# A change to a kernel

A Trainium2 kernel in Tile. Each change is traced through the code before it is run; then its result is given, and at the end why.

## The inputs

From the reference program:

~~~python
D_MODEL = 1024
BATCH = 1
SEQ = 256
DEPTH = 2
MLA_HEADS = 4
MLA_NOPE = 128
MLA_ROPE = 64
MLA_V = 128
MLA_Q_RANK = 384
MLA_KV_RANK = 256
ROPE_THETA = 10000.0
DIFF_HEADS = 4
DIFF_QK = 64
DIFF_V = 2 * DIFF_QK
MIX_WIDTH = MLA_HEADS * MLA_V + DIFF_HEADS * DIFF_V
IN_SIZES = (MLA_Q_RANK, MLA_KV_RANK, MLA_ROPE,
            DIFF_HEADS * 2 * DIFF_QK, DIFF_HEADS * 2 * DIFF_QK, DIFF_HEADS * DIFF_V)
IN_COLS = MLA_Q_RANK + MLA_KV_RANK + MLA_ROPE + 3 * DIFF_HEADS * 2 * DIFF_QK
NUM_BUCKETS = 32
MAX_DISTANCE = 128
D_FF_DENSE = 2816
N_EXPERTS = 8
TOP_K = 2
D_FF_EXPERT = 3584
N_DENSE = (DEPTH + 1) // 2
N_MOE = DEPTH // 2
DN_ALPHA = (2 * DEPTH) ** 0.25
DN_BETA = (8 * DEPTH) ** -0.25
BLOCK_Q = 128
PLE_DIM = 256
N_EVEN = (DEPTH + 1) // 2
N_ODD = DEPTH // 2
RG_WIDTH = 512
RG_BLOCKS = 8
RG_BLOCK = RG_WIDTH // RG_BLOCKS
RG_CONV = 4
RG_C = 8.0
ML_HEADS = 4
ML_HEAD_DIM = 128
ML_WIDTH = ML_HEADS * ML_HEAD_DIM
ML_CONV = 4
ML_CHUNK = 64
AT_HEADS = 16
def setup_inputs(seed=0):
    out = dict(first_inputs(seed))
    for name, value in second_inputs(seed + 1).items():
        if name != "x":
            out[name + "_2"] = value
    return out
def setup_inputs(seed=0):
    import zlib
    import numpy as np
    out = dict(_drawn_inputs(seed))
    spreads = {}
    factors = {'mla_q_norm': 8.0,
     'mla_kv_norm': 8.0,
     'diff_lambda': 2.745,
     'diff_norm': 6.262,
     'norm_ple_2': 5.795,
     'rg_b_a_2': 8.0,
     'rg_b_x_2': 8.0,
     'ml_conv_b_2': 7.6,
     'at_q_norm_2': 8.0,
     'at_k_norm_2': 8.0,
     'at_sinks_2': 52.279,
     'ff_conv_b_2': 4.494}
    for name, (base, spread) in spreads.items():
        noise = np.random.default_rng([zlib.crc32(name.encode()), seed]).standard_normal(out[name].shape)
        drawn = base * np.exp(spread * noise) if base else spread * noise
        out[name] = __import__('jax').numpy.asarray(drawn.astype(out[name].dtype))
    for name, factor in factors.items():
        out[name] = (out[name] * factor).astype(out[name].dtype)
    return out
~~~

## The kernel

This version passes the check below. Parts that the changes do not touch are left out, as marked.

~~~python
import heapq
import math
from contextlib import ExitStack
import concourse.bass as bass
import concourse.tile as tile
from concourse import mybir
from concourse._compat import with_exitstack
F32 = mybir.dt.float32
F32R = mybir.dt.float32r
I32 = mybir.dt.int32
AF = mybir.ActivationFunctionType
ALU = mybir.AluOpType
AX = mybir.AxisListType
ADD, SUB, MUL, MAX = ALU.add, ALU.subtract, ALU.mult, ALU.max
P = 128
D = 1024
KD = D // P
S = 256
NT = S // P
DN_ALPHA = 4.0 ** 0.25
LAMBDA_INIT = [0.8 - 0.6 * math.exp(-0.3 * l) for l in range(2)]
C_COLS = 704
CW = 352
FF_DENSE = 2816
FF_EXP = 3584
LAST_PIECES = ((0, 512), (512, 256), (768, 256))
DOWN_LAG = 1
N_EXP = 8
NEG = -1e30
# ... lines 30 to 36 stand in the diff
    at = 0
    for name, n in (("ident", 128), ("mask", 256), ("band", 256), ("uincl", 128), ("ustrict", 128),
                    ("sstrict", 128), ("ones", 128), ("iota", 256), ("ropetm", 128), ("tri", 128),
                    ("invf", 32)):
        CST[name] = (at, at + n)
        at += n
    return at
CST_COLS = _cst_layout()
PP = {}
def _pp_layout():
    at = 0
    for name, n in (("dnorm", 2), ("hy_b", 16), ("cv_w", 48), ("cv_b", 12), ("rg_ba", 4), ("rg_bx", 4),
                    ("rg_lam", 4), ("ml_n", 4), ("ff_w", 144), ("ff_b", 48)):
        PP[name] = (at, at + n)
        at += n
    return at
PP_COLS = _pp_layout()
ROWS = ["ln1_g0", "ln1_b0", "ln2_g0", "ln2_b0", "ln1_g1", "ln1_b1", "ln2_g1", "ln2_b1",
        "mix0", "ffn0", "ple0", "mix1", "ffn1", "ple1", "c0", "c1", "hyvo", "misc"]
class Ops:
    def __init__(self, nc, tc, sb, psum, wpack, rows):
        self.nc, self.tc, self.sb, self.psum = nc, tc, sb, psum
        self.wpack, self.rows = wpack, rows
        self.at = 0
        self.ahead, self.parts, self.ready, self.behind = [], [], [], []
        self.early = {}
        self.clock, self.seq, self.pending = 0, 0, []
    def later(self, n, fn, *args):
        self.seq += 1
        heapq.heappush(self.pending, (self.clock + n, self.seq, fn, args))
    def tick(self):
        self.clock += 1
        while self.pending and self.pending[0][0] <= self.clock:
            _, _, fn, args = heapq.heappop(self.pending)
            fn(*args)
    def drain(self):
        while self.pending:
            self.clock = max(self.clock, self.pending[0][0])
            _, _, fn, args = heapq.heappop(self.pending)
            fn(*args)
    def prefetch(self, n, F, h=1024):
        for _ in range(n):
            self.ahead.append(self._load(F, h))
    def _load(self, F, h):
        src = self.wpack[self.at:self.at + P * F].rearrange("(p f) -> p f", p=P)
        self.at += P * F
        if self.at - P * F in self.early:
            return self.early.pop(self.at - P * F)
        parts = []
        for c in range(0, F, h):
            t = self.sb.tile([P, 1024], F32, tag="raw", name="raw", bufs=RAW_BUFS)
            w = min(h, F - c)
            self.nc.sync.dma_start(t[:, :w], src[:, c:c + w])
            parts.append(t[:, :w])
        return parts
    def prefetch_early(self, at, blocks, wide=False):
        for b in blocks:
            a0 = at + b * P * 2048
            src = self.wpack[a0:a0 + P * 2048].rearrange("(p f) -> p f", p=P)
            w = 1024 if wide else 512
            tiles = [(self.xtile if wide else self.slot)(name="early") for _ in range(2048 // w)]
            for j, t in enumerate(tiles):
                self.nc.sync.dma_start(t, src[:, j * w:(j + 1) * w])
            self.early[a0] = tiles if wide else [Row(tiles[0:2]), Row(tiles[2:4])]
    def split(self, src, hi, lo):
        ins = self.nc.scalar.copy(hi, src)
        self.nc.vector.tensor_tensor(lo, src, hi.bitcast(F32), op=SUB)
        return ins
    def wsplit(self, raw):
        n = raw.shape[-1]
        hi = self.sb.tile([P, 1024], F32R, tag="wh", name="wh", bufs=W_BUFS)
        lo = self.sb.tile([P, 1024], F32R, tag="wl", name="wl", bufs=W_BUFS)
        self.behind = [(ins, k - 1) for ins, k in self.behind if k]
        with ExitStack() as st:
            for ins, _ in self.behind:
                st.enter_context(self.tc.issue_after(ins))
            for c, w, part in raw.pieces() if isinstance(raw, Row) else [(0, n, raw)]:
                self.split(part, hi[:, c:c + w], lo[:, c:c + w])
        return hi[:, :n], lo[:, :n]
    def _split_next(self, F, n):
# ... lines 117 to 125 left out
    def hold(self, ins, count):
        self.behind.append((ins.ins, count))
# ... lines 128 to 133 left out
    def slot(self, dt=F32, name="s"):
        return self.sb.tile([P, 512], dt, tag="s", name=name, bufs=S_BUFS)
    def xtile(self, dt=F32, name="x"):
        return self.sb.tile([P, D], dt, tag="x", name=name, bufs=X_BUFS)
    def piece(self, name, c0, n):
        t = self.slot(name="row_" + name)
        i = ROWS.index(name)
        src = self.rows[i:i + 1, c0:c0 + n]
        self.nc.gpsimd.dma_start(t[:, :n], bass.AP(tensor=src.tensor, offset=src.offset, ap=[[0, P], [1, n]]))
        return t[:, :n]
    def row(self, name):
        return [self.piece(name, c, 512) for c in (0, 512)]
    def small(self, n, name="sm", dt=F32):
        return self.sb.tile([P, 32], dt, tag="sm", name=name, bufs=SM_BUFS)[:, :n]
# ... lines 148 to 177 left out
    def to_xT(self, y, t, X, ident):
        nc = self.nc
        c = slice(t * P, (t + 1) * P)
        for g in range(2):
# ... lines 182 to 184 left out
            for h in range(2):
                p3 = pt[:, h * S:(h + 1) * S].rearrange("p (k q) -> p k q", k=2)
                self.split(p3, X.hi[2 * g + h][:, :, c], X.lo[2 * g + h][:, :, c])
    def gemm(self, lhs, parts, nt, head=0, mid=None, skew=0):
        seq = []
        for banks, ks, first, last, w, done in parts:
            kh = 1024 // w
            for i in range(0, len(ks), 2 * kh):
                grp = ks[i:i + 2 * kh]
                for j in range(0, len(grp), kh):
                    kk = grp[j:j + kh]
                    seq.append((banks, kk, w, len(grp) * w, kh * w, first, last, done if kk[-1] == ks[-1] else None))
        held = []
        N = len(seq)
        def emit(items, ts):
            for t in ts:
                for (banks, kk, w, _, _, first, last, _), hi, lo in items:
                    for j, k in enumerate(kk):
                        lh, ll = lhs(k, t)
                        self.mm3(banks[t][:, :w], lh, ll, hi[:, j * w:(j + 1) * w], lo[:, j * w:(j + 1) * w],
                                 k == first, k == last)
        for i, s in enumerate(seq):
            held.append((s, *self.half(s[3], s[4])))
            if i < head:
                if i == head - 1:
                    emit(held, [0])
                    if mid:
                        mid()
                    emit(held, range(1, nt))
                    held = []
            elif i < N - skew:
                emit(held, range(nt))
                held = []
            elif i == N - 1:
                emit(held, [0])
                emit(held, range(1, nt))
            if s[-1]:
                s[-1]()
            self.tick()
    def banks(self, nt=NT):
        return [self.ps("pg") for _ in range(nt)]
    def gemm_cm(self, hi, lo, K, X, out):
        for k in range(K):
            self.mm3(out, hi[:, k * P:(k + 1) * P], lo[:, k * P:(k + 1) * P], X.Hk(k), X.Lk(k), k == 0, k == K - 1)
class Row:
    def __init__(self, tiles):
        self.tiles = tiles
        self.shape = (P, 512 * len(tiles))
    def pieces(self):
        return [(512 * i, 512, t) for i, t in enumerate(self.tiles)]
class XT:
    def __init__(self, tiles):
        self.hi, self.lo = tiles[:4], tiles[4:]
    def Hk(self, k):
        return self.hi[k // 2][:, k % 2, :]
    def Lk(self, k):
        return self.lo[k // 2][:, k % 2, :]
    def __call__(self, k, t):
        c = slice(t * P, (t + 1) * P)
        return self.Hk(k)[:, c], self.Lk(k)[:, c]
class Pairs(XT):
    def __init__(self, hi, lo):
        self.hi, self.lo = ([s.rearrange("p (k s) -> p k s", k=2) for s in v] for v in (hi, lo))
@with_exitstack
def net_kernel(ctx, tc, a, out, taps=None, upto=99):
    nc = tc.nc
    v, act, pe = nc.vector, nc.scalar, nc.tensor
    sb = ctx.enter_context(tc.tile_pool(name="sb", bufs=1))
    psum = ctx.enter_context(tc.tile_pool(name="psum", bufs=1, space=bass.MemoryType.PSUM))
    dram = ctx.enter_context(tc.tile_pool(name="dram", bufs=1, space=bass.MemoryType.DRAM))
    o = Ops(nc, tc, sb, psum, a["wpack"], a["rows"])
    ALLK = list(range(KD))
    tsl = lambda t: slice(t * P, (t + 1) * P)
    nsl = lambda n: slice(n * 512, (n + 1) * 512)
    hsl = lambda j: slice(j * S, (j + 1) * S)
    pair = lambda ap: ap.rearrange("p (j s) -> p j s", j=2)
    heads = lambda ap, n: ap.rearrange("p (h d) -> p h d", h=n)
    def tap(name, ap):
        if taps and name in taps:
            nc.gpsimd.dma_start(taps[name], ap)
# ... lines 265 to 274 stand in the diff
    pp = sb.tile([P, PP_COLS], F32, tag="pp", name="pp")
    nc.sync.dma_start(pp, a["pp"])
    C = {k: cst[:, u:w] for k, (u, w) in CST.items()}
    Q = {k: pp[:, u:w] for k, (u, w) in PP.items()}
    ident = C["ident"]
    x0 = [o.xtile(name=f"x_{t}") for t in range(NT)]
    bias = [o.slot(name="bias") for _ in range(2)]
    def load_x():
        for t in range(NT):
            nc.sync.dma_start(x0[t], a["x"][tsl(t), :])
    def bias_rows():
        oneh = o.slot(name="oneh")
        nc.sync.dma_start(oneh[:33, :384], a["oneh"])
        relb = o.small(4, "relb")
        v.memset(relb[32:33, :], NEG)
        nc.sync.dma_start(relb[:32, :], a["relb"])
        flip = o.slot(name="flip")
        nc.sync.dma_start(flip[:, :P], a["flip"])
        def product():
            pb = o.ps("pbias")
            pe.matmul(pb[:4, :384], relb[:33, :], oneh[:33, :384], start=True, stop=True)
            brow = o.slot(name="brow")
            v.tensor_copy(brow[:4, :384], pb[:4, :384])
            bdram = dram.tile([4, 384], F32, tag="bd", name="bdram")
            nc.gpsimd.dma_start(bdram, brow[:4, :384])
            bf = [o.slot(name="bf") for _ in range(2)]
            for g in range(2):
                nc.gpsimd.dma_start(pair(bf[g]), bass.AP(tensor=bdram.tensor, offset=bdram.offset + 768 * g,
                                                         ap=[[1, P], [384, 2], [1, S]]))
            o.later(11, finish, bf)
        def finish(bf):
            for g in range(2):
                pb = o.ps("pbias")
                pe.matmul(pb, flip[:, :P], bf[g], start=True, stop=True)
                v.tensor_scalar(bias[g], pb, 8.0, None, op0=MUL)
        o.later(2, product)
    class LayerNorm:
        def __init__(self, x, gname, bname):
            self.x, self.out, self.st = x, [None] * NT, [None] * NT
            self.G, self.B = o.row(gname), o.row(bname)
        def acc(self, t, n, bank):
            if self.out[t] is None:
                self.out[t], self.st[t] = o.xtile(name="r"), o.small(12, "bn")
            r = self.out[t][:, nsl(n)]
            v.scalar_tensor_tensor(r, self.x[t][:, nsl(n)], DN_ALPHA, bank, op0=MUL, op1=ADD)
            self.stat(t, n)
        def stat(self, t, n):
            v.bn_stats(self.st[t][:, n * 6:(n + 1) * 6], self.out[t][:, nsl(n)])
        def fin(self, t):
            r = self.out[t]
            mv = o.small(2, "mv")
            v.bn_aggr(mv, self.st[t])
            rstd = o.rsqrt(mv[:, 1:2], 1, 1e-5)
            for n in range(2):
                c = nsl(n)
                v.scalar_tensor_tensor(r[:, c], r[:, c], mv[:, 0:1], self.G[n], op0=SUB, op1=MUL)
                self.end = v.scalar_tensor_tensor(r[:, c], r[:, c], rstd, self.B[n], op0=MUL, op1=ADD)
            return r
    class RmsNorm:
        def __init__(self, x, gname, comb=None):
            self.x, self.out, self.ss, self.y = x, [None] * NT, [None] * NT, [None] * NT
            self.G = o.row(gname)
            self.comb = comb or (lambda dst, t, n, bank: v.tensor_tensor(dst, x[t][:, nsl(n)], bank, op=ADD))
        def acc(self, t, n, bank):
            if self.out[t] is None:
                self.out[t] = o.xtile(name="xn")
            self.comb(self.out[t][:, nsl(n)], t, n, bank)
            self.stat(t, n)
        def stat(self, t, n):
            if self.ss[t] is None:
                self.ss[t], self.y[t] = o.small(3, "rss"), o.xtile(name="rmy")
            act.activation(self.y[t][:, nsl(n)], self.out[t][:, nsl(n)], AF.Square, scale=1.0 / 32,
                           accum_out=self.ss[t][:, n:n + 1])
        def fin(self, t):
            y, ss = self.y[t], self.ss[t]
            v.tensor_tensor(ss[:, 2:3], ss[:, 0:1], ss[:, 1:2], op=ADD)
            rstd = o.rsqrt(ss[:, 2:3], 1, 1e-6)
            for n in range(2):
                c = nsl(n)
                self.end = v.scalar_tensor_tensor(y[:, c], self.out[t][:, c], rstd, self.G[n], op0=MUL, op1=MUL)
# ... lines 355 to 371 left out
            v.tensor_tensor(ss[:, 2:3], ss[:, 0:1], ss[:, 1:2], op=ADD)
            self.rstd[t] = o.rsqrt(ss[:, 2:3], 1, 1e-6)
    def boundary(norm, accs, nxt):
        X = o.new_xT("nT")
        if nxt:
            o.presplit(PRE, *nxt)
        accs(0)
        y0 = norm.fin(0)
        with tc.issue_after(norm.end.ins):
            o.to_xT(y0, 0, X, ident)
            accs(1)
            y1 = norm.fin(1)
        return X, lambda: o.to_xT(y1, 1, X, ident)
    def two_norms(r, names, nxt):
        X = o.new_xT("nT")
        G, B, G2 = (o.row(n) for n in names)
        y = [o.xtile(name="rmy") for _ in range(NT)]
        ends = []
        if nxt:
            o.presplit(2, *nxt)
        st, mv, ss = ([o.small(n, "tn") for _ in range(NT)] for n in (24, 2, 3))
        half = lambda t, n: r[t][:, nsl(n)]
        rs = [None] * NT
        def bn(t, i):
            v.bn_stats(st[t][:, i * 6:(i + 1) * 6], r[t][:, i * 256:(i + 1) * 256])
        def center(t):
            v.bn_aggr(mv[t], st[t])
            rs[t] = o.rsqrt(mv[t][:, 1:2], 1, 1e-5)
            for n in range(2):
                v.scalar_tensor_tensor(half(t, n), half(t, n), mv[t][:, 0:1], G[n], op0=SUB, op1=MUL)
        def layer(t):
            for n in range(2):
                v.scalar_tensor_tensor(half(t, n), half(t, n), rs[t], B[n], op0=MUL, op1=ADD)
                act.activation(y[t][:, nsl(n)], half(t, n), AF.Square, scale=1.0 / 32, accum_out=ss[t][:, n:n + 1])
        def rms(t):
            v.tensor_tensor(ss[t][:, 2:3], ss[t][:, 0:1], ss[t][:, 1:2], op=ADD)
            r2 = o.rsqrt(ss[t][:, 2:3], 1, 1e-6)
            for n in range(2):
                ins = v.scalar_tensor_tensor(y[t][:, nsl(n)], half(t, n), r2, G2[n], op0=MUL, op1=MUL)
            ends.append(ins)
        for i in range(3):
            for t in range(NT):
                bn(t, i)
        bn(0, 3)
        center(0)
        layer(0)
        rms(0)
        bn(1, 3)
        center(1)
        with tc.issue_after(ends[0].ins):
            o.to_xT(y[0], 0, X, ident)
            layer(1)
            rms(1)
        if nxt:
            o.hold(ends[1], W_BUFS)
        return X, lambda: o.to_xT(y[1], 1, X, ident)
    def proj(lhs, K, norm, nxt, mid=None):
        b = [o.banks(), o.banks()]
        ks = list(range(K))
        def first():
            for t in range(NT):
                o.later(2, norm.acc, t, 0, b[0][t])
        o.gemm(lhs, [(b[0], ks, 0, K - 1, 512, first), (b[1], ks, 0, K - 1, 512, None)], NT,
               head=HEAD if mid else 0, mid=mid, skew=SKEW)
        o.drain()
        return boundary(norm, lambda t: norm.acc(t, 1, b[1][t]), nxt)
    def proj_late(lhs, early, late, norm, nxt, before=None, end=None):
        b = [o.banks(), o.banks()]
        o.gemm(lhs, [(b[0], early, early[0], -1, 512, None), (b[1], early, early[0], -1, 512, None)], NT)
        o.drain()
        o.gemm(lhs, [(b[0], late, -1, late[-1], 512, None), (b[1], late, -1, late[-1], 512, None)], NT, skew=SKEW)
        if before:
            before()
        def accs(t):
            for n in range(2):
                norm.acc(t, n, b[n][t])
        return (end or boundary)(norm, accs, nxt)
    BIG = 3.0e38
    def exp_logits(e, ps, shift, scale, nmx, den, start=BIG):
        v.tensor_tensor_reduce(out=e, in0=ps, in1=shift, scale=scale, scalar=start, op0=ADD, op1=ALU.min, accum_out=nmx)
# ... lines 452 to 459 stand in the diff
            lt = o.slot(name="lamt")
            for j in range(2):
                u = 2 * j * 64
                v.tensor_tensor(lt[:, j * 64:(j + 1) * 64], lamr[:, u:u + 64], lamr[:, u + 64:u + 128], op=MUL)
                v.tensor_reduce(ls[:, j:j + 1], lt[:, j * 64:(j + 1) * 64], axis=AX.X, op=ADD)
            act.activation(ls[:, 2:4], ls[:, 0:2], AF.Exp)
            v.tensor_tensor(ls[:, 4:5], ls[:, 3:4], ls[:, 2:3], op=SUB)
            v.tensor_scalar(ls[:, 5:6], ls[:, 4:5], LAMBDA_INIT[l], None, op0=SUB)
            v.tensor_scalar(dng, Q["dnorm"][:, l:l + 1], 1.0 - LAMBDA_INIT[l], None, op0=MUL)
        neglam = ls[:, 5:6]
        cs = [o.xtile(name=f"c{t}") for t in range(NT)]
        ss = o.small(4, "css")
        for n in range(2):
            bc = o.banks()
            o.gemm(X, [(bc, ALLK, 0, KD - 1, CW, None)], NT, head=HEAD if n == 0 and mid else 0, mid=mid)
            def copy_c(n=n, bc=bc):
                for t in range(NT):
                    if n == 0:
                        act.copy(cs[t][:, :CW], bc[t][:, :CW])
                    else:
                        v.tensor_copy(cs[t][:, CW:C_COLS], bc[t][:, :CW])
            o.later(2, copy_c)
        o.later(1, lam_chain)
        cq = [o.slot(F32R, "cqh") for _ in range(2)], [o.slot(F32R, "cql") for _ in range(2)]
        ckv = [o.slot(F32R, "ckvh")], [o.slot(F32R, "ckvl")]
        CQ, CKV = Pairs(*cq), Pairs(*ckv)
        krz = pair(o.slot(name="krz"))
        nc.gpsimd.memset(krz, 0.0)
        krs = [o.slot(name="kr") for _ in range(NT)]
        def c_norm():
            junk = o.slot(name="junk")
            for t in range(NT):
                act.activation(junk[:, :384], cs[t][:, :384], AF.Square, scale=384 ** -0.5, accum_out=ss[:, t:t + 1])
                act.activation(junk[:, :256], cs[t][:, 384:640], AF.Square, scale=1.0 / 16, accum_out=ss[:, 2 + t:3 + t])
            rc = o.rsqrt(ss, 4, 1e-6)
            for t in range(NT):
                c, kr = cs[t], krs[t]
                v.scalar_tensor_tensor(c[:, :384], c[:, :384], rc[:, t:t + 1], Gq, op0=MUL, op1=MUL)
                v.scalar_tensor_tensor(c[:, 384:640], c[:, 384:640], rc[:, 2 + t:3 + t], Gkv,
                                       op0=MUL, op1=MUL)
                cos, sin = C["ropetm"][:, t * 64:t * 64 + 32], C["ropetm"][:, t * 64 + 32:t * 64 + 64]
                x1, x2 = c[:, 640:672], c[:, 672:704]
                tmp = kr[:, 128:256]
                v.tensor_tensor(kr[:, 0:32], x1, cos, op=MUL)
                v.tensor_tensor(tmp[:, 0:32], x2, sin, op=MUL)
                v.tensor_tensor(kr[:, 32:64], x2, cos, op=MUL)
                v.tensor_tensor(tmp[:, 32:64], x1, sin, op=MUL)
                v.tensor_tensor(kr[:, 0:32], kr[:, 0:32], tmp[:, 0:32], op=SUB)
                v.tensor_tensor(kr[:, 32:64], kr[:, 32:64], tmp[:, 32:64], op=ADD)
                v.tensor_copy(kr[:, 64:128], kr[:, 0:64])
        o.later(3, c_norm)
        def c_transpose(t):
            c, cols = cs[t], tsl(t)
            pa, pb = o.ps("pca"), o.ps("pcb")
            for k in range(3):
                pe.transpose(pa[:, k * P:(k + 1) * P], c[:, k * P:(k + 1) * P], ident)
            pe.transpose(pa[:, 384:512], krs[t][:, 0:128], ident)
            for k in range(2):
                pe.transpose(pb[:, k * P:(k + 1) * P], c[:, 384 + k * P:384 + (k + 1) * P], ident)
            def evac():
                o.split(pair(pa[:, :S]), CQ.hi[0][:, :, cols], CQ.lo[0][:, :, cols])
                o.split(pa[:, S:384], CQ.hi[1][:, 0, cols], CQ.lo[1][:, 0, cols])
                o.split(pair(pb[:, :S]), CKV.hi[0][:, :, cols], CKV.lo[0][:, :, cols])
                v.tensor_copy(krz[0:64, 0, cols], pa[0:64, 384:512])
                v.tensor_copy(krz[64:128, 1, cols], pa[64:128, 384:512])
            o.later(1, evac)
        o.later(6, c_transpose, 0)
        o.later(7, c_transpose, 1)
        dq = [o.slot(name="dq") for _ in range(2)]
        kz = [o.slot(name="kz") for _ in range(4)]
        for h in range(4):
            nc.gpsimd.memset(kz[h], 0.0)
        def put_dqk(ch, pc):
            if ch < 4:
                act.copy(dq[ch // 2][:, hsl(ch % 2)], pc)
            else:
                z = pair(kz[ch - 4])
                act.copy(z[0:64, 0, :], pc[0:64, :])
                v.tensor_copy(z[64:128, 1, :], pc[64:128, :])
        for ch in range(8):
# ... lines 540 to 635 left out
        hi, lo = o.half(2048)
# ... lines 637 to 644 left out
        hi, lo = o.half(2048)
# ... lines 646 to 678 left out
        def mla_pv(h, t, pT):
# ... lines 680 to 686 left out
            if mdone[g] == 4:
                o.later(0.5, lambda: setattr(o, 'mark', o.split(pair(pmo[g]), mg.hi[g], mg.lo[g])))
# ... lines 689 to 697 left out
    def ffn_up(lhs, F, nt, mid=None):
        hT = {}
        def unit(ci, w, pg, pu):
# ... lines 701 to 714 left out
            def evac():
                for t in range(nt):
                    hi, lo = o.slot(F32R, "hh"), o.slot(F32R, "hl")
                    o.split(pt[t][:, :w], hi[:, :w], lo[:, :w])
                    hT[ci, t] = hi, lo
            return silu, mul, transpose, evac
        for ci, c0 in enumerate(range(0, F, 512)):
# ... lines 722 to 724 left out
            first = ci == 0 and mid
            o.gemm(lhs, [(pg, ALLK, 0, KD - 1, w, None)], nt, head=HEAD if first else 0, mid=mid if first else None)
# ... lines 727 to 735 left out
    def route(norm, accs, nxt):
# ... lines 737 to 786 left out
        with tc.issue_after(norm.end.ins):
# ... lines 788 to 807 left out
    def moe(x, xh, xl, gate, pos, gates):
# ... lines 809 to 812 left out
        def dispatch(pr, at):
            dd, dt = o.slot(F32R, "dd"), o.slot(F32R, "dt")
            Xp = o.new_xT("xp")
            def onehot():
                for t in range(NT):
                    for j in range(2):
                        e = 2 * pr + j
                        ins = v.tensor_scalar(dd[:, t * S + j * P:t * S + (j + 1) * P], C["iota"][:, :P],
                                              pos[:, t * 8 + e:t * 8 + e + 1], None, op0=ALU.is_equal)
                if pr == 0:
                    o.hold(ins, 2 * W_BUFS)
# ... lines 824 to 843 left out
        def combine(e, dt, py, c0, w, wait):
            j = e % 2
            yh, yl = o.slot(F32R, "yh")[:, :w], o.slot(F32R, "yl")[:, :w]
            o.split(py, yh, yl)
# ... lines 848 to 943 left out
        o.prefetch(RAW_BUFS // 2 - 1, 2048)
# ... lines 945 to 966 left out
    def hy_mixer(X, mid):
        mg = o.new_xT("hyT")
        vo = o.row("hyvo")
        gb = o.piece("misc", 512, 8)
# ... lines 971 to 983 left out
        o.split(wif[:, :64], wih[:, :64], wih[:, 64:128])
# ... lines 985 to 1100 left out
        def rg_out(g):
            v.tensor_tensor(rr[g], rr[g], gg[g], op=MUL)
            o.split(pair(rr[g]), mg.hi[g], mg.lo[g])
# ... lines 1104 to 1185 left out
        while any(f is rg_out for _, _, f, _ in o.pending):
            o.tick()
        return mg
    def ple_load(l):
# ... lines 1190 to 1192 left out
        o.split(pr, ph, plo)
# ... lines 1194 to 1210 left out
    def conv_ffn(l, X, norm, nxt):
        hh = [o.slot(F32R, "fh") for _ in range(12)]
        hl = [o.slot(F32R, "fl") for _ in range(12)]
        def unit(ch, pz):
# ... lines 1215 to 1223 left out
            o.split(h, hh[ch // 2][:, hsl(ch % 2)], hl[ch // 2][:, hsl(ch % 2)])
# ... lines 1225 to 1241 left out
    def rope2_tables():
# ... lines 1243 to 1266 left out
        misc = o.piece("misc", 520, 144)
        tab = o.slot(name="rope2")
        for t in range(NT):
            for qk in range(2):
                for i, (tr, half) in enumerate(((0, 0), (1, 1), (0, 1), (1, 0))):
                    at = ((t * 2 + qk) * 4 + i) * 32
                    g = misc[:, qk * 64 + half * 32:qk * 64 + half * 32 + 32]
                    v.tensor_tensor(tab[:, at:at + 32], cs[:, tr * 64 + t * 32:tr * 64 + (t + 1) * 32], g, op=MUL)
        return tab, misc
    def swa_mixer(X, mid, rstd):
        tab, misc = rope2_tables()
        snk = o.small(32, "snk")
        v.tensor_copy(snk[:, 0:16], misc[:, 128:144])
        v.tensor_scalar(snk[:, 16:32], misc[:, 128:144], -1.0, None, op0=MUL)
# ... lines 1281 to 1378 left out
        def at_pv(j, t, pT):
# ... lines 1380 to 1390 left out
            if adone[g] == 4:
                o.later(0.6, lambda: o.split(pair(pao[g]), mg.hi[g], mg.lo[g]))
# ... lines 1393 to 1411 left out
    def body():
        o.later(1, bias_rows)
        o.later(12, load_x)
        w512, wcm, wc = (2048, 1024), (2048, 1024), (4 * CW, 2 * CW)
        late4, early4 = [0, 1, 2, 3], [4, 5, 6, 7]
        def moe_early():
            o.experts = o.at
            o.prefetch(RAW_BUFS // 2 - 1, 2048)
            with tc.issue_after(o.mark.ins):
                o.prefetch_early(o.experts, EARLY)
        x, X, mid = x0, X0, None
# ... lines 1423 to 1486 left out
        def first():
            for t in range(NT):
                o.later(2, last, t, 0)
        o.gemm(X, [(b[0], ALLK, 0, KD - 1, 512, first), (b[1], ALLK, 0, KD - 1, 512, None)], NT, head=HEAD, mid=mid, skew=SKEW)
# ... lines 1491 to 1519 left out
def _blocks(np, i):
    cat = lambda bs: np.concatenate(bs, axis=1)
    out = []
    def mixer1(l):
        W = i["w_in"][l]
        for n in range(2):
            for kg in range(2):
                out.append(_tm(W, 4 * kg, 4, n * CW, CW))
# ... lines 1528 to 1618 left out
def _layout(np, i):
# ... lines 1620 to 1622 left out
    m["xT"] = np.ascontiguousarray(i["x"][0].T)
# ... lines 1624 to 1656 left out
    row("misc", np.concatenate([i["diff_lambda"].reshape(-1), b[3072:3080], i["at_q_norm_2"][0], i["at_k_norm_2"][0],
# ... lines 1658 to 1688 left out
~~~

## The check

Each version is built for the chip and then run in the instruction-level simulator with its race detector on. The run must end, and the outputs must be finite and agree with the reference within bounds. A version can fail by a data race, a semaphore race, a deadlock, NaN or inf, wrong values, a read of memory that it has not written, or a refusal by the build. The simulator fills memory that was never written with NaN and refuses most reads of bytes that still belong to an earlier tile. Tile gives a tile its slot at its first write; tiles of one tag take their slots in the order in which the code first writes them, while other ready work may be reordered; a deadlock over slots is found when the kernel is built. The race detector takes semaphore waits and drains, with what follows from them, as order. Queue order serves between TensorE's matmuls and transposes, except in the row-tile case below; on another engine it does not order a compute instruction's write after an earlier compute instruction's read, whatever the distance. It also counts as data races, when nothing orders them, two engines on one PSUM bank and 32-partition quadrant, reads included; two matmuls from different row tiles of one tiling mode into one bank and quadrant; and two Pool instructions in which different Q7 cores both read or both write the same 16 partitions, the cores being counted from each operand's start partition. A wait on an engine's compute instruction covers its earlier compute instructions. Most reads of SBUF or PSUM bytes last written under another tensor's name are refused, padding included.

## Change 1, to the kernel above

~~~diff
--- before.py
+++ after.py
@@ -30,7 +30,7 @@
 MAGIC = 0x5F3759DF
 SKEW, HEAD, PRE = 4, 4, 2
 EARLY, EARLY2, EARLY_X = (6, 12, 18, 24), (32, 40, 48), (56,)
-RAW_BUFS, W_BUFS, S_BUFS, X_BUFS, SM_BUFS = 7, 8, 36, 8, 20
+RAW_BUFS, W_BUFS, S_BUFS, X_BUFS, SM_BUFS = 8, 7, 38, 8, 20
 EXP_FLOATS = 3 * D * FF_EXP
 CST = {}
 def _cst_layout():
@@ -265,10 +265,13 @@
     X0 = o.new_xT("x0T")
     for g in range(2):
         xin = sb.tile([P, 4, S], F32, tag="raw", name="xin", bufs=RAW_BUFS)
-        nc.sync.dma_start(xin, a["xT"][g * 512:(g + 1) * 512, :].rearrange("(k p) s -> p k s", p=P))
         for h in range(2):
-            o.split(xin[:, 2 * h:2 * h + 2, :], X0.hi[2 * g + h], X0.lo[2 * g + h])
-        o.prefetch(1, 4 * CW, 2 * CW)
+            k = 2 * g + h
+            nc.sync.dma_start(xin[:, 2 * h:2 * h + 2, :],
+                              a["xT"][k * S:(k + 1) * S, :].rearrange("(k p) s -> p k s", p=P))
+            first = o.split(xin[:, 2 * h:2 * h + 2, :], X0.hi[k], X0.lo[k])
+            if h == 0:
+                o.prefetch(1, 4 * CW, 2 * CW)
     cst = sb.tile([P, CST_COLS], F32, tag="cst", name="cst")
     nc.sync.dma_start(cst, a["cst"])
     o.prefetch(1, 4 * CW, 2 * CW)
@@ -452,8 +455,9 @@
         act.activation(e, e, AF.Exp, bias=nmx, scale=-1.0, accum_out=den)
     def mixer1(l, X, mid):
         mg = o.new_xT("mgT")
-        Gq, Gkv = o.piece(f"c{l}", 0, 384), o.piece(f"c{l}", 384, 256)
-        lamr = o.piece("misc", l * S, S)
+        with tc.issue_after(first.ins):
+            Gq, Gkv = o.piece(f"c{l}", 0, 384), o.piece(f"c{l}", 384, 256)
+            lamr = o.piece("misc", l * S, S)
         ls = o.small(8, "lam")
         dng = o.small(1, "dng")
         def lam_chain():
~~~

### Trace

1. The hunks in order.
 - Constants: `RAW_BUFS` 7 to 8, `W_BUFS` 8 to 7, `S_BUFS` 36 to 38. These set the slot counts of tags `raw`, `wh`, `wl` and `s`. They also enter `RAW_BUFS // 2 - 1`, `o.hold(ends[1], W_BUFS)` and `o.hold(ins, 2 * W_BUFS)`.
 - Input load: one DMA of `[128, 4, 256]` per `xin` becomes two of `[128, 2, 256]`, each before its own split. The weight prefetch moves between the halves, and the last split's instruction is kept as `first`.
 - `mixer1`: the three `o.piece` loads are wrapped in `tc.issue_after(first.ins)`.

2. Space. A `raw` slot is 1024 fp32 = 4096 bytes per partition, and `xin` at 4 x 256 fp32 is also 4096. `wh` and `wl` are 4096 each, and `s` is 512 x 4 = 2048. The change is +4096 - 4096 - 4096 + 2 x 2048 = 0 bytes. The total is exactly that of the passing kernel, so the sum need not be formed.

3. Input rows. Does each half get the right rows?
 - The old line took `g * 512` onward with k = 0..3 groups of 128, and half h used groups 2h and 2h+1. Its rows start at 512g + 256h.
 - The new line takes `a["xT"][k * S:(k + 1) * S, :]` with k = 2g + h and S = 256, so its rows start at 512g + 256h.
 - First trip g=0, h=0: k=0, rows 0..255. Next h=1: k=1, rows 256..511. Then k=2, rows 512..767. Last k=3, rows 768..1023.
 - The source splits into 2 groups of 128 rows and the destination `xin[:, 2 * h:2 * h + 2, :]` is `[128, 2, 256]`. The shapes agree.
 - The split targets `X0.hi[k]` and `X0.lo[k]` are the same tiles as `2 * g + h`.

4. Written bytes of `xin`. Can a split read the half not yet loaded?
 - Split h reads only `2h:2h+2`, the range that the DMA directly above it writes under the same tile.
 - The second DMA writes bytes disjoint from the first split's read, inside the same slot. If the dependency were kept coarser than that, it would only add a wait of the second DMA on the first split, and that split depends on nothing later.
 - The DMA's partitions come from dim 0 and the later steps stay within the row, as the Trainium skill's SBUF page asks. No bytes are read unwritten.

5. Slot order of `raw` at the start. First writes are now `xin0`, two raws, `xin1`, two raws, then two more after `cst`. `F = 4 * CW = 1408` with `h = 704` gives two tiles per block.
 - The second half of `xin0` is not a first write, so the order is the old one.
 - The eight tiles fit eight slots, where formerly the eighth waited on `xin0`.
 - The second DMA of `xin0` stands behind two prefetch DMAs on the sync queue, but those have free slots. Nothing waits in a circle.

6. Deeper prefetch. `RAW_BUFS // 2 - 1` goes from 2 to 3, so `moe_early` and the second place queue three 2048-wide blocks, which is six raw tiles of eight.
 - Does this collide with the early blocks? `EARLY` starts at block 6, while the prefetch covers blocks 0, 1 and 2. The dictionary key is the address, so `_load` still pops the block where it arrives. The address advances with `self.at`, whatever the depth.
 - Does it overfill? The start of the kernel already queues three blocks (six tiles) plus `xin` tiles, in seven slots in the passing version. Six of eight leaves two. The consumer's lines 117 to 125 are left out, so its exact load position is not visible. The printed depth stays below the slot count.

7. Fewer split buffers. Can seven `wh`/`wl` pairs be too few?
 - `gemm` with a head holds items i = 0..3, then emits `[0]`, calls `mid`, and emits the rest. That is four live pairs.
 - With `skew = 4` and N = 8, items 0..3 are emitted at once and items 4..7 are held until i = 7. Again four.
 - `presplit(PRE, ...)` with PRE = 2 is written after the previous gemm's matmuls, and these pairs are in turn consumed by the next gemm or loop that takes halves. Four held and two ready make six, still under seven.
 - Loops in the left-out lines that take halves directly cannot be counted. The two visible `o.half(2048)` calls in `mixer1` show one pair each.

8. `hold` counts. `hold(ends[1], W_BUFS)` now orders seven later splits and `hold(ins, 2 * W_BUFS)` fourteen. `wsplit` turns each into an `issue_after` on an instruction already traced. Such edges point only backwards in the code, and a smaller count removes edges. The data in the split is untouched, because slot release is tracked separately.

9. The name `first`. It is bound in `net_kernel` and read in `mixer1` by closure.
 - `split` returns `ins`, the scalar copy, and `.ins` of such a result is already used in `o.mark.ins`.
 - The other uses in `net_kernel`, `def first()` in `proj` and in `body` and `first = ci == 0 and mid` in `ffn_up`, are locals of those functions. They do not rebind the outer name.
 - Whether a left-out line of `mixer1` binds it cannot be seen. None printed does.
 - After the loop it holds the k = 3 copy.

10. The `issue_after` block. The edge goes to a ScalarE copy, from instructions traced on that copy's engine. `piece` issues `nc.gpsimd.dma_start`, on Pool. The edge therefore either does not arise or, if it did, would order the row loads after the k = 3 split.
 - That split needs `xin1`'s second DMA and the `X0` tiles, all written in code before the pieces and needing nothing from them. No cycle follows either way.
 - The rows are still read through Tile's own semaphores, so a NoSync edge removes no wait.
 - The pieces keep their place among the `s` first writes, and that tag has two more slots.

11. Weighing. No PSUM bank, matmul flag or arithmetic changes. The riskiest access is the split reading `xin[:, 2 * h:2 * h + 2, :]` half by half, closed by the DMA into the same slice directly above it. The remaining risk is a slot deadlock in unseen code from seven split pairs or the deeper prefetch, since the printed demand reaches six pairs and six raw tiles. The forecast is that the check passes.

Verdict before the run: it passes the check (chance of passing: 83 in 100).

### Result

The version passed the check.

## Why change 1 passed

A near version deadlocked:

~~~text
DeadlockException: Deadlock detected!
Tile w2_13574 (needed by I-13642, InstDMACopy from kernel.py::895) is waiting for a slot of tag 'x' of pool 'sb' (bufs=7); all of that tag's slots are held by r_4412, r_4413, w2_13573, xh_4260, xh_4261, xl_4262, xl_4263.
If the tiles on a line above must be live at the same time, raise bufs= for their tag or give some of them another tag.
  line 1685, in kernel: with tile.TileContext(nc) as tc:
~~~

From that version to this one:

~~~diff
--- before.py
+++ after.py
@@ -31,5 +31,5 @@
 SKEW, HEAD, PRE = 4, 4, 2
 EARLY, EARLY2, EARLY_X = (6, 12, 18, 24), (32, 40, 48), (56,)
-RAW_BUFS, W_BUFS, S_BUFS, X_BUFS, SM_BUFS = 7, 7, 42, 7, 20
+RAW_BUFS, W_BUFS, S_BUFS, X_BUFS, SM_BUFS = 8, 7, 38, 8, 20
 EXP_FLOATS = 3 * D * FF_EXP
 CST = {}
@@ -266,8 +266,11 @@
     for g in range(2):
         xin = sb.tile([P, 4, S], F32, tag="raw", name="xin", bufs=RAW_BUFS)
-        nc.sync.dma_start(xin, a["xT"][g * 512:(g + 1) * 512, :].rearrange("(k p) s -> p k s", p=P))
         for h in range(2):
-            o.split(xin[:, 2 * h:2 * h + 2, :], X0.hi[2 * g + h], X0.lo[2 * g + h])
-        o.prefetch(1, 4 * CW, 2 * CW)
+            k = 2 * g + h
+            nc.sync.dma_start(xin[:, 2 * h:2 * h + 2, :],
+                              a["xT"][k * S:(k + 1) * S, :].rearrange("(k p) s -> p k s", p=P))
+            first = o.split(xin[:, 2 * h:2 * h + 2, :], X0.hi[k], X0.lo[k])
+            if h == 0:
+                o.prefetch(1, 4 * CW, 2 * CW)
     cst = sb.tile([P, CST_COLS], F32, tag="cst", name="cst")
     nc.sync.dma_start(cst, a["cst"])
@@ -453,6 +456,7 @@
     def mixer1(l, X, mid):
         mg = o.new_xT("mgT")
-        Gq, Gkv = o.piece(f"c{l}", 0, 384), o.piece(f"c{l}", 384, 256)
-        lamr = o.piece("misc", l * S, S)
+        with tc.issue_after(first.ins):
+            Gq, Gkv = o.piece(f"c{l}", 0, 384), o.piece(f"c{l}", 384, 256)
+            lamr = o.piece("misc", l * S, S)
         ls = o.small(8, "lam")
         dng = o.small(1, "dng")
~~~

The rule comes from the message: all tiles of one tag that must be live together need a slot each, or the build finds a deadlock and gives no program. The new slot line, `RAW_BUFS, W_BUFS, S_BUFS, X_BUFS, SM_BUFS = 8, 7, 38, 8, 20`, is the easiest place to break this one. The code's sizes make it an exact trade: one `raw` slot (+4096 bytes), two `s` slots (+4096), less one `wh` and one `wl` slot (-8192).

The near version also has `W_BUFS` 7, but it cuts `X_BUFS` to 7. Its message lists seven holders of tag `x`: `r_4412`, `r_4413`, `w2_13573`, `xh_4260`, `xh_4261`, `xl_4262`, `xl_4263`. `w2_13574` is the eighth. Eight in `X_BUFS`, also the passing kernel's value, gives it a slot. The near version's `raw` 7 and `s` 42 are not what its message names; whether raising `X_BUFS` alone would cure it is not run.

For `wh` and `wl`, `gemm` holds at most four pairs with `HEAD` or `SKEW` at 4, and two more counted for `PRE` make a bound of six of seven; the bodies of `half` and `presplit` and the expert loops are left out and show no count, and there only the pass speaks. A build deadlock reaches no chip.

The trace in hindsight. The forecast was right. Step 7 carried most of it, as a bound: four held pairs and two presplit ones fit seven slots. Step 2's sum of zero bytes and step 5's eight first writes of `raw` recount correctly. Steps 6 and 7 rested partly on left-out lines, the consumer of the prefetch, `presplit` and the expert loops; the pass settles for the build that seven pairs and the deeper prefetch do not deadlock. The trace never looked at tag `x`, whose count of eight stays as it was and is just enough for the tiles that the near version's message names.

To carry over. When a change trades slots between pool tags at equal bytes, a fitting sum proves only space: for each tag that loses a slot, count the tiles that must be live together, at every place that uses the tag.
